# A change to a kernel

A Trainium2 kernel in raw Bass. Each change is traced through the code before it is run; then its result is given, and at the end why.

## The inputs

From the reference program:

~~~python
D_MODEL = 1024
BATCH = 1
SEQ = 512
DEPTH = 1
CTX_LEN = 256
GRID_W = 64
EPS = 1e-6
N_ATTN_HEADS = 8
ATTN_DH = 64
ATTN_DV = 2 * ATTN_DH
ATTN_QK_DIM = N_ATTN_HEADS * 2 * ATTN_DH
ATTN_V_DIM = N_ATTN_HEADS * ATTN_DV
ATTN_SCALE = ATTN_DH ** -0.5
ATTN_QBLOCK = 128
ROPE_THETA = 10000.0
ROPE_AXIS_DIM = ATTN_DH // 2
D_SSD = D_MODEL
SSD_HEADDIM = 64
SSD_HEADS = D_SSD // SSD_HEADDIM
SSD_GROUPS = 4
SSD_HPG = SSD_HEADS // SSD_GROUPS
SSD_STATE = 128
SSD_CONV_W = 3
SSD_CHUNK = 64
XBC_DIM = D_SSD + 2 * SSD_GROUPS * SSD_STATE
IN_SPLITS = (ATTN_QK_DIM, 2 * ATTN_QK_DIM, 2 * ATTN_QK_DIM + ATTN_V_DIM, 2 * ATTN_QK_DIM + ATTN_V_DIM + D_SSD, 2 * ATTN_QK_DIM + ATTN_V_DIM + D_SSD + XBC_DIM, 2 * ATTN_QK_DIM + ATTN_V_DIM + D_SSD + XBC_DIM + 2 * SSD_HEADS)
IN_COLS = IN_SPLITS[-1] + 2 * D_MODEL
N_EXPERTS = 64
EXPERT_FF = 256
SHARED_FF = 256
TOP_K = 8
N_EXPERT_GROUPS = 8
TOPK_GROUPS = 4
ROUTED_SCALE = 2.5
MOE_BLOCK = 128
DEPTH_2 = 2
HEAD_DIM = 64
def setup_inputs(seed=0):
    out = dict(first_inputs(seed))
    for name, value in second_inputs(seed + 1).items():
        if name != "x":
            out[name + "_2"] = value
    return out
def setup_inputs(seed=0):
    import zlib
    import numpy as np
    out = dict(_drawn_inputs(seed))
    spreads = {}
    factors = {'lam_k2': 2.92, 'd_skip': 2.817, 'conv_b_2': 4.95}
    for name, (base, spread) in spreads.items():
        noise = np.random.default_rng([zlib.crc32(name.encode()), seed]).standard_normal(out[name].shape)
        drawn = base * np.exp(spread * noise) if base else spread * noise
        out[name] = jnp.asarray(drawn.astype(out[name].dtype))
    for name, factor in factors.items():
        out[name] = (out[name] * factor).astype(out[name].dtype)
    return out
~~~

## The kernel

This version passes the check below. Parts that the changes do not touch are left out, as marked.

~~~python
import itertools
import numpy as np
import concourse.bass as bass
from concourse import mybir
from contextlib import ExitStack
F32 = mybir.dt.float32
ACT = mybir.ActivationFunctionType
ALU = mybir.AluOpType
AX = mybir.AxisListType.X
P = 128
D = 1024
KD = D // P
SEQ = 512
NT = SEQ // P
CTX = 256
NC = CTX // P
# ... lines 17 to 28 left out
        self.sem, self.n = sem, 0
# ... lines 30 to 46 left out
        self.ps = ctx.enter_context(nc.psum_tensor("banks", [P, 8, GW], F32))
# ... lines 48 to 85 left out
    def sem(self, name):
        self.uid += 1
        s = self.nc.alloc_semaphore(f"{name}_{self.uid}")
        self.sems.append(s)
        return s
# ... lines 91 to 105 left out
        for at, k, w, src in parts:
# ... lines 107 to 153 left out
    def ahead(self, sp, tiles, pairs=()):
# ... lines 155 to 160 left out
        tiles, self.early = tiles[self.early:], 0
# ... lines 162 to 265 left out
        at = (2 * k + v) * P
# ... lines 267 to 320 left out
A_HEADS, A_W = 12, 768
KA = A_W // P
B_HEADS = 16
DH = 64
# ... lines 325 to 327 left out
def dilated_attention(c, triples, pair, tiles):
    nc = c.nc
    J = len(triples)
    with ExitStack() as s:
        room = c.over(c.hT, "joint_room", [P, KD * SEQ], F32)
        pr = room[:, 0:3 * A_W].rearrange("p (i n) -> p i n", i=3)
        prT = c.over(c.hT, "joint_turned", [P, 2, A_W], F32, 3 * A_W)
        top = c.sb(s, "maxima", [P, 3])
        nm = c.sb(s, "minus_max", [P, 3])
        total = c.sb(s, "sums", [P, 3])
# ... lines 338 to 341 left out
        expd = c.sem("jt_exp")
# ... lines 343 to 345 left out
        copied = c.sem("jt_copied")
        summed = c.sem("jt_summed")
# ... lines 348 to 350 left out
        def scores(i):
            return c.ps[:, 2 * (i % 2):2 * (i % 2) + 2].rearrange("p b n -> p (b n)")[:, 0:A_W]
# ... lines 353 to 391 left out
        def _(act):
            for i in range(J + 4):
                if i < J:
                    act.wait_ge(biased, i + 1)
                    nc.scalar.activation(pr[:, i % 3], pr[:, i % 3], ACT.Exp, bias=nm[:, i % 3:i % 3 + 1],
                                         scale=DH ** -0.5, accum_out=total[:, i % 3:i % 3 + 1]).then_inc(expd, 1)
# ... lines 398 to 586 left out
    def square(self, c, act, t, junk):
        c.nc.scalar.activation(junk, c.x[:, t], ACT.Square, scale=1.0 / 32, accum_out=self.mean[:, t:t + 1]).then_inc(self.squared, 1)
    def root(self, c, pool, t):
        at = slice(t, t + 1)
# ... lines 591 to 594 left out
class Turn:
    def __init__(self, c, row, xg, rs, rooted, banks, high, low):
        self.row, self.xg, self.rs, self.rooted, self.banks, self.high, self.low = row, xg, rs, rooted, banks, high, low
# ... lines 598 to 605 left out
    def turn(self, c, pe, t, settle=False):
        pe.wait_ge(self.weighted, t + 1)
        for k in range(KD):
            last = c.nc.tensor.transpose(c.ps[:, self.banks(t, k // 4), (k % 4) * P:(k % 4 + 1) * P], self.xg[:, t % 2, k * P:(k + 1) * P], c.ident[:])
            if k % 4 == 3:
                last.then_inc(self.turned, 1)
            elif settle and k == 0:
                c.split.settle(last)
    def half(self, c, t, h):
        return c.ps[:, self.banks(t, h)].rearrange("p (k n) -> p k n", n=P)
    def high_out(self, c, act, t):
        for h in range(2):
            act.wait_ge(self.turned, 2 * t + h + 1)
            c.nc.scalar.activation(self.high(t, h), self.half(c, t, h), ACT.Copy).then_inc(self.highs, 1)
# ... lines 620 to 623 left out
class Residual:
# ... lines 625 to 632 left out
    def square(self, c, act, t, rows):
        act.wait_ge(self.done, t + 1)
        if t >= 2:
            if rows:
                act.wait_ge(rows.squared, t - 1)
            else:
                act.wait_ge(self.added, t - 1)
        c.nc.scalar.activation(self.ft[:, t % 2].rearrange("p (b n) -> p b n", b=2), self.both(c, t), ACT.Square, scale=1.0 / 32,
                               accum_out=self.mean[:, t:t + 1]).then_inc(self.squared, 1)
    def root(self, c, pool, t):
        at = slice(t, t + 1)
# ... lines 644 to 656 left out
        self.c, self.res, self.rows, self.turn = c, res, rows, turn
    def act(self, act):
        c, res, rows, turn = self.c, self.res, self.rows, self.turn
        def square(t):
            act.wait_ge(res.added, t + 1)
            rows.square(c, act, t, res.ft[:, t % 2])
# ... lines 663 to 686 left out
        c, res, turn = self.c, self.res, self.turn
# ... lines 688 to 701 left out
        c, turn = self.c, self.turn
# ... lines 703 to 718 left out
        c, res, rows, turn = self.c, self.res, self.rows, self.turn
        def square(t):
            act.wait_ge(res.added, t + 1)
            rows.square(c, act, t, res.ft[:, t % 2])
# ... lines 723 to 742 left out
        c, res, turn = self.c, self.res, self.turn
# ... lines 744 to 756 left out
        c, turn, begun = self.c, self.turn, self.begun
# ... lines 758 to 791 left out
        c, res, rows, turn = self.c, self.res, self.rows, self.turn
        def square(t):
            act.wait_ge(res.added, t + 1)
            rows.square(c, act, t, res.ft[:, t % 2])
# ... lines 796 to 808 left out
        c, res, turn = self.c, self.res, self.turn
# ... lines 810 to 842 left out
        rows, turn = rows_of(s, scratch[1])
# ... lines 844 to 881 left out
def ffn(c, l, big, src, gain, next_rows, ahead, early, store, opened, following):
    nc, t = c.nc, c.t
    w_up, w_down = t["w_up_2"][l], t["w_down_2"][l]
    with ExitStack() as s:
# ... lines 886 to 891 left out
        columns = c.sb(s, "tap_columns", [P, 4, 2 * KF])
        conv, bias = columns[:, 0:3], columns[:, 3]
# ... lines 894 to 966 left out
        def _(act):
            def lhs_part(i):
# ... lines 969 to 974 left out
                nc.scalar.activation(parts_of(i)[0], gT[:, first:first + n], ACT.Copy).then_inc(lhs_high, 1)
            c.split.high(c, act)
            for f in range(KF + 1):
# ... lines 978 to 981 left out
                if f < KF:
                    for v in range(2):
# ... lines 984 to 987 left out
                        nc.scalar.activation(a[:, f % 2, v], c.ps[:, 2 * (f % 4) + v], ACT.Identity, scale=conv[:, 2, ch:ch + 1],
                                             bias=bias[:, ch:ch + 1]).then_inc(begun, 1)
# ... lines 990 to 1058 left out
        self.c, self.turn = c, turn
# ... lines 1060 to 1078 left out
class ForgetBeside:
    def __init__(self, c, s, fx, t, lf):
# ... lines 1081 to 1085 left out
        self.ready, self.summed, self.parted = c.sem("forget_ready"), c.sem("forget_summed"), c.sem("forget_parted")
# ... lines 1087 to 1093 left out
    def pe(self, pe, i, left):
# ... lines 1095 to 1100 left out
        if i == 5:
# ... lines 1102 to 1106 left out
            last.then_inc(self.summed, 1)
    def act(self, act, i):
        c, fx = self.c, self.fx
        if i == 3:
            act.wait_ge(self.ready, 1)
            c.nc.scalar.activation(fx.e, fx.e, ACT.Exp, scale=-1.0).then_inc(self.ready, 1)
            act.wait_ge(self.ready, 2)
            c.nc.scalar.activation(fx.e, fx.e, ACT.Ln, bias=1.0).then_inc(self.ready, 1)
        if i == 6:
            act.wait_ge(self.summed, 1)
            c.nc.scalar.activation(fx.chigh[:], c.ps[0:3 * B_HEADS, 4], ACT.Copy).then_inc(self.parted, 1)
# ... lines 1118 to 1139 left out
class FoxRoom:
# ... lines 1141 to 1146 left out
        self.pr = [c.over(big, f"probs{i}", [P, 2, SEQ], F32, at * SEQ) for i, at in enumerate((10, 12, 14, 20))]
# ... lines 1148 to 1157 left out
        at = c.split.highs % 2
# ... lines 1159 to 1164 left out
    def low(self, c, pool, f, to, values, half):
        at = slice(half * CTX, (half + 1) * CTX)
        pool.wait_ge(self.prepared, PREPARED * f + 2)
        c.nc.gpsimd.tensor_tensor(to[f % 2][:, 1, at], values[:, f, at], to[f % 2][:, 0, at].bitcast(F32), ALU.subtract).then_inc(self.prepared, 1)
# ... lines 1169 to 1180 left out
def fox(c, t, room):
    nc = c.nc
    U = KD * NT
    room.more(c)
    pT, qp, kp, pr, vp = room.pT, room.qp, room.kp, room.pr, room.vp
    PB = len(pr)
    own = slice(0, DH), slice(DH, P)
    oT = [c.rounded(room.kT), c.rounded(room.qT)]
    with ExitStack() as s:
        nm = c.sb(s, "minus_max", [P, 2, 2])
        l = c.sb(s, "sums", [P, PB, 2])
        scored = c.sem("fox_scored")
        maxed = c.sem("fox_maxed")
        expd = c.sem("fox_exp")
        normed = c.sem("fox_normed")
        turned = c.sem("fox_turned")
        copied = c.sem("fox_copied")
# ... lines 1198 to 1218 left out
        def _(pe):
            for n in range(U + 3):
                if n < U:
# ... lines 1222 to 1225 left out
                    if n >= 2:
                        pe.wait_ge(expd, 2 * (n - 1))
# ... lines 1228 to 1236 left out
                if j >= 0:
                    f, i = divmod(j, NT)
                    pe.wait_ge(copied, j + 1)
# ... lines 1240 to 1247 left out
                if 0 <= j < U:
                    pe.wait_ge(normed, j + 1)
                    if j:
                        pe.wait_ge(copied, j)
# ... lines 1252 to 1256 left out
        def _(act):
            for n in range(U + 4):
                j = n - 2
                if 0 <= j < U:
# ... lines 1261 to 1264 left out
                    nc.scalar.activation(pT[j % 2][:, :, 0:j % NT + 1].rearrange("p s b n -> p s (b n)"), c.ps[:, 4:6, 0:W], ACT.Copy).then_inc(copied, 1)
                if n < U:
# ... lines 1267 to 1270 left out
                    for z in range(2):
                        nc.scalar.activation(pr[n % PB][:, z, 0:W], c.ps[:, 2 * (n % 2) + z, 0:W], ACT.Exp, bias=nm[:, n % 2, z:z + 1],
                                             accum_out=l[:, n % PB, z:z + 1]).then_inc(expd, 1)
                j = n - 4
                if j >= 0 and j % NT == NT - 1:
                    f = j // NT
                    act.wait_ge(headed, j + 1)
                    nc.scalar.activation(oT[0][:, f], c.ps[:, 6 + f % 2], ACT.Copy).then_inc(highed, 1)
# ... lines 1279 to 1281 left out
        def _(dve):
            for n in range(U + 4):
                if n < U:
                    dve.wait_ge(scored, n + 1)
                    if n >= 2:
                        dve.wait_ge(expd, 2 * (n - 1))
                    nc.vector.tensor_reduce(nm[:, n % 2], c.ps[:, 2 * (n % 2):2 * (n % 2) + 2, 0:(n % NT + 1) * P], AX, ALU.max, negate=True).then_inc(maxed, 1)
                j = n - 1
                if 0 <= j < U:
                    W = (j % NT + 1) * P
                    dve.wait_ge(expd, 2 * (j + 1))
# ... lines 1293 to 1305 left out
def block2(c, out, y_dram, acc):
# ... lines 1307 to 1314 left out
    with ExitStack() as s2:
# ... lines 1316 to 1340 left out
        with ExitStack() as s:
# ... lines 1342 to 1346 left out
            with ExitStack() as sa:
# ... lines 1348 to 1378 left out
                for cc in range(4):
                    own = slice(cc * P, (cc + 1) * P)
                    for hd in range(4):
# ... lines 1382 to 1384 left out
                        triples.append(dict(
                            scores=[(0, SEQ, wide[0], wide[1]), (SEQ, P, near[0], near[1][:, own]), (SEQ + P, P, far[0], far[1][:, own])],
                            mask=mask[:, cc],
                            values=[(p0, [(b, value(hd, b)) for b in range(NT)]), (p0, [(NT, value(hd + 4, cc))]), (p0, [(NT + 1, value(hd + 8, cc))])]))
# ... lines 1389 to 1495 left out
    row = (np.arange(SEQ) // 64).astype(np.float32)
# ... lines 1497 to 1511 left out
TC = NC + NT
# ... lines 1513 to 1556 left out
def front(c, h, hc, low, lowc, lam, cond, subln, ssd_gain, yT, xt, btok, bT, cT, taps, bias, loads, conv_first):
    nc, t = c.nc, c.t
    flat = lambda a: a[:].rearrange("p a b -> p (a b)")
    with ExitStack() as s:
# ... lines 1561 to 1567 left out
        columns = spare[:, 0:COLUMNS]
# ... lines 1569 to 1584 left out
        summed, lifted, rooted = c.sem("fr_summed"), c.sem("fr_lifted"), c.sem("fr_rooted")
# ... lines 1586 to 1628 left out
            def turn(i):
                pe.wait_ge(scaled, i + 1)
                if i >= 2:
                    pe.wait_ge(taken_v, i - 1)
                    pe.wait_ge(taken_a, i - 1)
                for k in range(KD):
                    last = nc.tensor.transpose(c.ps[:, 4 + 2 * (i % 2) + k // 4, (k % 4) * P:(k % 4 + 1) * P], xs[:, i % 2, k * P:(k + 1) * P], c.ident[:])
                    if k % 4 == 3:
                        last.then_inc(turned, 1)
# ... lines 1638 to 1662 left out
        def _(act):
            def square(i):
                if i:
                    act.wait_ge(summed, i)
                nc.scalar.activation(sq, src[i], ACT.Square, scale=1.0 / 32, accum_out=ss[:, i:i + 1]).then_inc(summed, 1)
            def take(i):
                act.wait_ge(turned, 2 * i + 2)
                nc.scalar.activation(place(i, 1), bank(i, 1), ACT.Copy).then_inc(taken_a, 1)
            def high(k):
                m = mcol[k // 4][:, :, k % 4]
                nc.scalar.activation(h[0][:, k], low[:, k], ACT.Identity, scale=m[:, 0, 0:1], bias=m[:, 1, 0:1]).then_inc(highs, 1)
                nc.scalar.activation(hc[0][:, k], lowc[:, k], ACT.Identity, scale=m[:, 0, 1:2], bias=m[:, 1, 1:2]).then_inc(highs, 1)
# ... lines 1675 to 1686 left out
            act.wait_ge(taken_v, TC)
            act.wait_ge(taken_a, TC)
# ... lines 1689 to 1692 left out
            nc.scalar.activation(le, le, ACT.Exp).then_inc(lamd, 1)
# ... lines 1694 to 1698 left out
        def _(pool):
            for n, (a, z) in enumerate(((0, 2), (2, NT), (NT, TC))):
                pool.wait_ge(summed, z)
# ... lines 1702 to 1706 left out
        def _(dve):
            L = lambda ins: c.vlink(dve, ins)
            def scale(i):
# ... lines 1710 to 1773 left out
            dve.wait_ge(taken_v, TC)
            dve.wait_ge(taken_a, TC)
# ... lines 1776 to 1794 left out
def ssd(c, s0, w_in, h, hc, xt, yT, drow, first):
# ... lines 1796 to 1818 left out
        at = (g * NT + tile) * GP
        return mm3(c, early_z[:, at:at + GP], [a[:, k, tile * P:(tile + 1) * P] for a in h], [a[:, k] for a in z_weights[g]], k == 0, k == KD - 1)
    with ExitStack() as s:
        btok = c.sb(s, "B_tokens", [P, TC, SSD_G * P], lined=False)
        with ExitStack() as b:
            taps = c.sb(b, "taps", [P, 3, 16])
            bias = c.sb(b, "conv_bias", [P, 16])
# ... lines 1826 to 1836 left out
            first(btok, bT, cT, taps, bias, loads, conv_tiles(w_in))
            conv_project(c, w_in, h, hc, xt, bT, cT, btok, taps, bias, yT[:].rearrange("p k n -> p (k n)"))
# ... lines 1839 to 1847 left out
            with ExitStack() as bb:
                z = c.sb(bb, "z", [P, TC, 2 * SSD_H])
# ... lines 1850 to 1861 left out
                summed = c.sem("dt_summed")
# ... lines 1863 to 1868 left out
                def _(pe):
# ... lines 1870 to 1875 left out
                    for tile in range(TC):
# ... lines 1877 to 1881 left out
                    for half in range(2):
# ... lines 1883 to 1886 left out
                        last.then_inc(summed, 1)
# ... lines 1888 to 1897 left out
                def _(act):
                    c.split.high(c, act)
                    nc.scalar.activation(arow[:], arow[:], ACT.Exp).then_inc(step, 1)
                    c.split.high(c, act)
                    c.split.high(c, act)
                    for n, (bank, a, z1) in enumerate(((3, 0, CTX), (2, CTX, CTX + SEQ))):
                        act.wait_ge(across, n + 1)
                        nc.scalar.activation(raw[:, a:z1], c.ps[0:2 * SSD_H, bank, 0:z1 - a], ACT.Copy).then_inc(rawed, 1)
                    act.wait_ge(step, 2)
                    nc.scalar.activation(dt[:], dt[:], ACT.Exp, scale=-1.0).then_inc(step, 1)
                    act.wait_ge(step, 3)
                    nc.scalar.activation(dt[:], dt[:], ACT.Ln, bias=1.0).then_inc(step, 1)
                    act.wait_ge(step, 6)
                    nc.scalar.activation(z[:], z[:], ACT.Ln).then_inc(step, 1)
                    for n in range(2):
                        act.wait_ge(summed, n + 1)
                        nc.scalar.activation(ex[:, 3 * n:3 * n + 3], c.ps[:, 1 + n, 0:18 * SSD_H], ACT.Exp)
                    act.wait_ge(turned, 1)
                    nc.scalar.activation(sums, c.ps[0:96, 3].rearrange("p (t n) -> p t n", n=P), ACT.Copy)
                @block.vector
                def _(dve):
# ... lines 1919 to 1923 left out
                    c.vlink(dve, nc.vector.tensor_tensor(z[:], c.ps[:, 0, 0:TC * 32].rearrange("p (t h) -> p t h", h=32),
                                                         dbias[:].unsqueeze(1).to_broadcast([P, TC, 32]), ALU.add))
# ... lines 1926 to 1929 left out
                    nc.vector.tensor_tensor(da[:], dt[:], arow[:].unsqueeze(1).to_broadcast([P, TC, 32]), ALU.mult).then_inc(step, 1)
                    nc.vector.tensor_scalar(z[:], dt[:], TINY, None, ALU.max).then_inc(step, 1)
        c.split.kept = None
        units = [(tile, g) for pair in ((0, 2), (1, 3)) for tile in range(NT) for g in pair]
        heads4 = lambda a: a.rearrange("p (h q) -> p h q", q=SSD_P)
        def rows_of(i):
            tile, g = units[i]
            return xt[:, tile + NC, g * GP:(g + 1) * GP]
        with ExitStack() as b:
# ... lines 1939 to 1955 left out
            def _(act):
# ... lines 1957 to 1959 left out
                for i in range(len(plan)):
# ... lines 1961 to 1963 left out
                    for hd in range(POOL_HEADS, SSD_H):
                        at = slice(hd * SSD_P, (hd + 1) * SSD_P)
                        last = nc.scalar.activation(to[:, at], rows[:, at], ACT.Copy, scale=weights[:, hd:hd + 1])
                    last.then_inc(weighted[1], 1)
                    if i == 0:
                        act.wait_ge(termed, 1)
                        nc.scalar.activation(building_r, c.ps[:, 7], ACT.Copy).then_inc(rounded, 1)
                    if i == 3:
                        act.wait_ge(split, 1)
                        for hd in range(HG):
                            nc.scalar.activation(exponents[:, :, hd], terms, ACT.Identity, scale=column(MOVES + hd), bias=column(STAYS + hd))
                    if i == 4:
                        for d in range(2):
                            nc.scalar.activation(own[:, :, d * P:(d + 1) * P], terms, ACT.Identity, scale=column(OWN + d), bias=column(ONE + d))
# ... lines 1978 to 2046 left out
    with ExitStack() as s:
        E = c.sb(s, "decays_of_pairs", [P, 3, 2, HG, P])
# ... lines 2049 to 2055 left out
        expd = c.sem("so_exp")
# ... lines 2057 to 2067 left out
        U = len(units)
        late = [g >= 2 for _, g in units]
        lates = lambda i: sum(late[0:i])
        @block.gpsimd
        def _(pool):
            for i in range(U + 2):
                if i < U:
                    tile, g = units[i]
# ... lines 2076 to 2090 left out
        def _(pe):
            for i in range(U + 1):
                if i < U:
                    tile, g = units[i]
# ... lines 2095 to 2121 left out
                if i < U and late[i]:
                    if tile == 0:
                        w = [a.rearrange("p (k n) -> p k n", n=GP) for a in c.split.take(pe)]
                    pe.wait_ge(expd, i + 1)
# ... lines 2126 to 2131 left out
        def _(act):
            def square(j):
                act.wait_ge(gated, j + 1)
                if j:
                    act.wait_ge(squared, j)
                nc.scalar.activation(sq[:], rows_of(j), ACT.Square, scale=1.0 / 16, accum_out=rs[:, j:j + 1]).then_inc(squared, 1)
            for i in range(U):
                tile, g = units[i]
                b = 4 * (i % 2)
                act.wait_ge(decayed, i + 1)
                nc.scalar.activation(E[:, i % 3].rearrange("p d h n -> p (d h n)"), c.ps[:, b + 1:b + 3].rearrange("p b n -> p (b n)"), ACT.Exp).then_inc(expd, 1)
# ... lines 2143 to 2153 left out
        def _(dve):
            L = lambda ins: c.vlink(dve, ins)
            c.split.low(c, dve)
            for i in range(U + 1):
                j = i - 1
                if i:
                    tile, g = units[j]
# ... lines 2161 to 2173 left out
                if i < U:
                    dve.wait_ge(expd, i + 1)
# ... lines 2176 to 2212 left out
def conv_project(c, w_in, h, hc, xt, bT, cT, btok, taps, bias, scratch):
    nc = c.nc
    N = 16
    ALL = CTX + SEQ
    parts = lambda i: ((0, CTX), (CTX, ALL)) if i < 12 else ((CTX, ALL),)
    with ExitStack() as s:
        c.split.buffers(c, s)
        ua, xf = (scratch[:, i * 2 * ALL:(i + 1) * 2 * ALL].rearrange("p (i n) -> p i n", n=ALL) for i in range(2))
# ... lines 2221 to 2238 left out
        def _(pe):
            for i in range(N + 1):
# ... lines 2241 to 2248 left out
                if i and i - 1 < 12:
# ... lines 2250 to 2254 left out
                    for tile in range(TC):
# ... lines 2256 to 2262 left out
        def _(act):
            c.split.high(c, act)
            for i in range(N + 2):
                if i + 1 < N:
                    c.split.high(c, act)
                if i < N:
# ... lines 2269 to 2271 left out
                    for a, z in parts(i):
                        last = nc.scalar.activation(ua[:, i % 2, a:z], bank(i, a), ACT.Identity, scale=taps[:, 1, i:i + 1], bias=bias[:, i:i + 1])
# ... lines 2274 to 2279 left out
                if i and i - 1 < 12:
                    j = i - 1
                    act.wait_ge(turned, j + 1)
                    nc.scalar.activation(tokens(j, 4, 6), c.ps[:, 5 + 2 * (j % 2), 0:2 * P].rearrange("p (t n) -> p t n", n=P), ACT.Copy).then_inc(taken_a, 1)
# ... lines 2284 to 2304 left out
def diff_attention(c, w_in, h, hc, lam, o_low, o_parts, gcol, hc_flat):
    nc, t = c.nc, c.t
    ALL = CTX + SEQ
    with ExitStack() as s:
        second = [a[:, 4:8].rearrange("p k n -> p (k n)") for a in o_parts]
        scratch = c.gate[:].rearrange("p i d -> p (i d)")
        with ExitStack() as sa:
# ... lines 2312 to 2319 left out
            for hh in range(2):
                with ExitStack() as sh:
                    qT = c.sb(sh, "qT", [P, 4, SEQ])
                    kT = c.sb(sh, "kT", [P, 4, ALL])
                    v = c.sb(sh, "v", [P, TC, GW])
# ... lines 2325 to 2328 left out
                    kh = xr[:, 0:4 * ALL].rearrange("p (h n) -> p h n", n=ALL)
                    qp = xr[:, 4 * ALL:4 * D].rearrange("p (i x n) -> p i x n", i=4, x=2)
# ... lines 2331 to 2338 left out
                    def work(out, rope, f, context, scale=1.0):
                        return dict(m=P, n=CTX if context else SEQ, out=out, rope=rope, scale=scale,
# ... lines 2341 to 2354 left out
                    for n in range(2):
                        jobs.append(([(KD, FT2, cols(w_in, V0 + hh * GW + n * FT2, FT2))], [token_work(tile, n) for tile in range(TC)]))
# ... lines 2357 to 2360 left out
                    if hh == 0:
                        following = [[(KD, FT2, cols(w_in, c0 + GW + n * FT2, FT2))] for c0 in (Q0, K0) for n in range(2)]
                        c.split.lend(second)
                    else:
                        following = merge_tiles(c)
                        c.split.lend(hc_flat)
                    diff_units(c, hh, qT, qp, kh, kl, v, o_low, o_parts, lam, gcol, scratch, following, opened[hh])
    return opened[1]
def diff_units(c, hh, qT, qp, kh, kl, v, o_low, o_parts, lam, gcol, scratch, following, opened):
    nc = c.nc
    ALL = CTX + SEQ
    units = [(tile, h) for tile in range(NT) for h in range(4)]
    U = len(units)
    halves_of = slice(0, 64), slice(64, P)
    with ExitStack() as s:
        pr = c.sb(s, "probs", [P, 3, 2, ALL])
        prT = scratch[:, 0:2 * ALL].rearrange("p (i t n) -> p i t n", i=2, t=TC)
        sq = scratch[:, 2 * ALL:2 * ALL + P]
        ob = scratch[:, 2 * ALL + P:2 * ALL + 4 * P].rearrange("p (i n) -> p i n", n=P)
        o_high, o_low_r = o_parts
        mx = c.sb(s, "minus_maxima", [P, 2, 2])
        ls = c.sb(s, "sums", [P, 3, 2])
        rl = c.sb(s, "one_over_sums", [P, 4, 2])
        ratio = c.sb(s, "ratios", [P, 2])
        ss = c.sb(s, "sum_squares", [P, 4 * NT])
        parted = c.sem("du_q_parted")
        scored = c.sem("du_scored")
        closed = c.sem("du_shared_bank_closed")
        maxed = c.sem("du_maxed")
        expd = c.sem("du_exp")
        mixed = c.sem("du_mixed")
        turned, turned_end = c.sem("du_turned"), c.sem("du_turned_last_tiles")
        copied, copied_end = c.sem("du_copied"), c.sem("du_copied_last_tiles")
        summed = c.sem("du_summed")
        squared = c.sem("du_squared")
        boxed = c.sem("du_boxed")
        lifted, rooted, scaled = c.sem("du_lifted"), c.sem("du_rooted"), c.sem("du_scaled")
        out_turned, out_full, out_high = c.sem("du_out_turned"), c.sem("du_out_full"), c.sem("du_out_high")
        out_low = c.sem("du_out_low")
        block = s.enter_context(nc.Block())
        def place(to, j):
            tile, h = units[j]
            return to[:, 4 * hh + h, tile * P:(tile + 1) * P]
        @block.sync
        def _(sp):
            c.split.ahead(sp, following)
        def scores(i):
            return c.ps[:, 3 * (i % 2):3 * (i % 2) + 3].rearrange("p b n -> p (b n)")
        steps = [(v2, k) for v2 in range(2) for k in range(KD - 1)]
        OPENS = {U: steps[0:5], U + 1: steps[5:10], U + 2: steps[10:]}
        @block.gpsimd
        def _(pool):
            def root(j):
                at = slice(j, j + 1)
                pool.wait_ge(parted, 2 * min(j + 6, U))
# ... lines 2416 to 2422 left out
            def parts(i):
                tile, h = units[i]
                if i >= 4:
                    pool.wait_ge(scored, i - 3)
                if i >= 6:
                    pool.wait_ge(rooted, i - 5)
                if i >= 9:
                    pool.wait_ge(out_low, i - 8)
                tok = slice(tile * P, (tile + 1) * P)
                if i:
                    pool.wait_ge(parted, 2 * i)
                nc.gpsimd.tensor_copy(qp[:, i % 4, 0], qT[:, h, tok]).then_inc(parted, 1)
                pool.wait_ge(parted, 2 * i + 1)
                nc.gpsimd.tensor_tensor(qp[:, i % 4, 1], qT[:, h, tok], qp[:, i % 4, 0].bitcast(F32), ALU.subtract).then_inc(parted, 1)
            for i in range(U + 8):
                if i < U:
                    parts(i)
                if 0 <= i - 5 < U:
                    root(i - 5)
                if i >= 8:
                    low(i - 8)
        @block.tensor
        def _(pe):
            def scores_of(i, part):
                h = units[i][1]
                near, far = ((0, 0, 512), (0, 512, ALL)), ((1, 0, 256), (1, 256, ALL))
                order = [(near[0], 0), (far[0], 0), (far[0], 1), (near[0], 1), (far[0], 2), (far[1], 0),
                         (near[0], 2), (far[1], 1), (near[1], 0), (near[1], 1), (far[1], 2), (near[1], 2)]
                for (m, a, z), n in order[6 * part:6 * part + 6]:
                    r = halves_of[m]
                    if (m, a, n) == (0, 512, 0):
                        pe.wait_ge(closed, i + 1)
                    q, k = ((0, kh), (0, kl), (1, kh))[n]
                    last = nc.tensor.matmul(scores(i)[:, m * ALL + a:m * ALL + z], qp[r, i % 4, q], k[r, h, a:z], start=n == 0, stop=n == 2)
                    if (m, a, n) == (1, 0, 2):
                        last.then_inc(closed, 1)
                return last
            def turn(j, tiles):
                for b in tiles:
                    last = nc.tensor.transpose(c.ps[:, 6 + b // 4, (b % 4) * P:(b % 4 + 1) * P], pr[:, j % 3, 0, b * P:(b + 1) * P], c.ident[:])
                return last
            def turn_out(m):
                pe.wait_ge(scaled, m + 1)
                nc.tensor.transpose(c.ps[:, 7, 3 * P:4 * P], ob[:, m % 3], c.ident[:]).then_inc(out_turned, 1)
            for i in range(U + 6):
                j = i - 3
                if 0 <= j < U:
                    pe.wait_ge(mixed, j + 1)
                    turn(j, range(0, 4)).then_inc(turned, 1)
                if i < U:
                    pe.wait_ge(parted, 2 * i + 2)
                    if i >= 2:
                        pe.wait_ge(expd, 2 * (i - 1))
                    scores_of(i, 0)
                if 0 <= j < U:
                    if j:
                        pe.wait_ge(boxed, j)
                    if j >= 4:
                        pe.wait_ge(out_full, j - 3)
                    turn(j, range(4, 6)).then_inc(turned_end, 1)
                if i < U:
                    scores_of(i, 1).then_inc(scored, 1)
                elif i in OPENS:
                    if i == U:
                        pe.wait_ge(expd, 2 * (U - 1))
                        opened.take(c, pe)
                    for v2, k in OPENS[i]:
                        opened.step(c, v2, k)
                if j >= U:
                    pe.wait_ge(boxed, U)
                    pe.wait_ge(out_full, j - 3)
                    turn_out(j - 3)
                elif j >= 0:
                    h = units[j][1]
                    pe.wait_ge(copied_end, j + 1)
                    if j >= 3:
                        turn_out(j - 3)
                    pe.wait_ge(copied, j + 1)
                    for b in range(TC):
                        last = nc.tensor.matmul(c.ps[:, 7, 2 * P:3 * P], prT[:, j % 2, b], v[:, b, h * P:(h + 1) * P], start=b == 0, stop=b == TC - 1)
                    last.then_inc(summed, 1)
        @block.scalar
        def _(act):
            def take_out(m):
                act.wait_ge(out_turned, m + 1)
                nc.scalar.activation(place(o_low, m), c.ps[:, 7, 3 * P:4 * P], ACT.Copy, scale=gcol[:]).then_inc(out_full, 1)
            def high_out(m):
                act.wait_ge(out_full, m + 1)
                nc.scalar.activation(place(o_high, m), place(o_low, m), ACT.Copy).then_inc(out_high, 1)
            def square(m):
                act.wait_ge(boxed, m + 1)
                nc.scalar.activation(sq, ob[:, m % 3], ACT.Square, scale=P ** -0.5, accum_out=ss[:, m:m + 1]).then_inc(squared, 1)
            for i in range(1, U + 7):
                j, e = i - 3, i - 1
                if 0 <= j < U:
                    act.wait_ge(turned, j + 1)
                    if j >= 2:
                        act.wait_ge(summed, j - 1)
                    nc.scalar.activation(prT[:, j % 2, 0:4].rearrange("p t n -> p (t n)"), c.ps[:, 6], ACT.Copy).then_inc(copied, 1)
                if 1 <= j <= U:
                    square(j - 1)
                if j >= 4:
                    high_out(j - 4)
                if 0 <= j < U:
                    act.wait_ge(turned_end, j + 1)
                    nc.scalar.activation(prT[:, j % 2, 4:6].rearrange("p t n -> p (t n)"), c.ps[:, 7, 0:2 * P], ACT.Copy).then_inc(copied_end, 1)
                if e < U:
                    act.wait_ge(maxed, e + 1)
                    if e >= 3:
                        act.wait_ge(turned_end, e - 2)
                    for m in range(2):
                        nc.scalar.activation(pr[:, e % 3, m], scores(e)[:, m * ALL:(m + 1) * ALL], ACT.Exp, bias=mx[:, e % 2, m:m + 1],
                                             accum_out=ls[:, e % 3, m:m + 1]).then_inc(expd, 1)
                if 0 <= j < U:
                    act.wait_ge(summed, j + 1)
                    if j >= 3:
                        act.wait_ge(out_turned, j - 2)
                    nc.scalar.activation(ob[:, j % 3], c.ps[:, 7, 2 * P:3 * P], ACT.Copy, scale=rl[:, j % 4, 0:1]).then_inc(boxed, 1)
                if 3 <= j < U + 3:
                    take_out(j - 3)
                if i == U - 4:
                    c.split.high_ahead(c, act)
        @block.vector
        def _(dve):
            L = lambda ins: c.vlink(dve, ins)
            for i in range(1, U + 5):
                e, k, m = i - 1, i - 2, i - 5
                if e < U:
                    dve.wait_ge(scored, e + 1)
                    if e >= 2:
                        dve.wait_ge(expd, 2 * (e - 1))
                    nc.vector.tensor_reduce(mx[:, e % 2], scores(e).rearrange("p (m n) -> p m n", n=ALL), AX, ALU.max, negate=True).then_inc(maxed, 1)
                if 0 <= k < U:
                    dve.wait_ge(expd, 2 * k + 2)
                    if k >= 4:
                        dve.wait_ge(squared, k - 3)
                    L(nc.vector.reciprocal(rl[:, k % 4], ls[:, k % 3]))
                    L(nc.vector.scalar_tensor_tensor(ratio[:, k % 2:k % 2 + 1], rl[:, k % 4, 1:2], lam[:], ls[:, k % 3, 0:1], ALU.mult, ALU.mult))
                    nc.vector.scalar_tensor_tensor(pr[:, k % 3, 0], pr[:, k % 3, 1], ratio[:, k % 2:k % 2 + 1], pr[:, k % 3, 0], ALU.mult, ALU.add).then_inc(mixed, 1)
                if m >= 0:
                    dve.wait_ge(rooted, m + 1)
                    nc.vector.tensor_scalar(ob[:, m % 3], ob[:, m % 3], ss[:, m:m + 1], None, ALU.mult).then_inc(scaled, 1)
                if i == U - 3:
                    c.split.low_ahead(c, dve)
def merge_tiles(c):
    t = c.t
# ... lines 2569 to 2571 left out
def merge(c, w_in, h, yT, o_parts, cond, early, opened):
    nc, t = c.nc, c.t
    with ExitStack() as s:
        mT = c.sb(s, "mergedT", [P, KD, SEQ])
        x_back = c.sem("x_back")
        with ExitStack() as b:
# ... lines 2578 to 2676 left out
            def _(act):
                c.split.high(c, act)
                c.split.high(c, act)
                for high, _, values in y_halves:
                    nc.scalar.activation(high, values, ACT.Copy).then_inc(y_high, 1)
# ... lines 2682 to 2693 left out
                for n, at in enumerate(pieces):
                    if n == 2:
                        act.wait_ge(left, KD)
                    nc.scalar.activation(o_parts[0][:, at], mT[:, at], ACT.Copy).then_inc(m_high, 1)
# ... lines 2698 to 2701 left out
            def _(dve):
# ... lines 2703 to 2718 left out
                def finish(q):
# ... lines 2720 to 2726 left out
                    elif q == 2:
# ... lines 2728 to 2738 left out
                for i in range(KD):
                    c.split.low(c, dve)
                    if i == 0:
                        for n, (high, low, values) in enumerate(y_halves):
                            dve.wait_ge(y_high, n + 1)
                            nc.vector.tensor_tensor(low, values, high.bitcast(F32), ALU.subtract).then_inc(y_low, 1)
# ... lines 2745 to 2778 left out
TABLE = MOST_BLOCKS + 8
# ... lines 2780 to 2789 left out
def experts(c, s, h_dram, table, y_dram, acc, early):
# ... lines 2791 to 2797 left out
    two = lambda name, shape, dt=F32: [c.sb(s, f"{name}{p}", shape, dt) for p in range(2)]
# ... lines 2799 to 2820 left out
    bias, small, iota = carve([E]), carve([64 + 8]), carve([TABLE])
# ... lines 2822 to 2828 left out
    at = used[0]
# ... lines 2830 to 2854 left out
        for v, (w, sem) in enumerate(((gate_w, gate_in), (up_w, up_in))):
# ... lines 2856 to 2858 left out
    def ahead(sp):
        for i, m in enumerate((0, 3, 4)):
            sp.dma_start(tri[:, i], t["tri"][m]).then_inc(landed, 16)
        sp.dma_start(bias, t["router_bias"].to_broadcast([P, E])).then_inc(landed, 16)
# ... lines 2863 to 2884 left out
    logits, scored, turned, copied, stored = (c.sem(f"ro_{n}") for n in ("logits", "scored", "turned", "copied", "stored"))
    kept, logits_turned, ranked = c.sem("ro_logits_kept"), c.sem("ro_logits_turned"), c.sem("ro_ranked")
    chosen, counted, blocked, summed, compared, numbered = (c.sem(f"ro_{n}") for n in ("chosen", "counted", "blocked", "summed", "compared", "numbered"))
# ... lines 2888 to 2903 left out
    with ExitStack() as sb:
# ... lines 2905 to 2909 left out
        def _(sp):
# ... lines 2911 to 2926 left out
            for tile in range(NT):
                sp.wait_ge(copied, 2 * tile + 2)
# ... lines 2929 to 2958 left out
        def _(pool):
# ... lines 2960 to 3022 left out
            for j in range(N + 3):
                if 6 <= j + 2 < N:
                    next_gather(j + 2)
                elif N - 2 <= j < N:
# ... lines 3027 to 3064 left out
        def _(pe):
# ... lines 3066 to 3090 left out
            for tile in range(NT):
# ... lines 3092 to 3094 left out
                if tile >= 2:
                    pe.wait_ge(copied, 2 * tile - 2)
# ... lines 3097 to 3111 left out
            mm1(c.ps[0:E, 0, 6 * E:6 * E + 1], tri[0:E, LE, 0:E], nbw[:, 0:1], start=True, stop=True).then_inc(summed, 1)
            shared_up(0, 1).then_inc(sh_up, 1)
            pe.wait_ge(copied, 2 * NT)
# ... lines 3115 to 3217 left out
        def _(act):
            x_bank = c.ps[:, 5:7].rearrange("p b (k n) -> p (b k) n", n=P)
            y_bank = c.ps[:, 3:5].rearrange("p b n -> p (b n)")
            def round_gate_up(n):
# ... lines 3222 to 3224 left out
                for v, landed in enumerate((gate_in, up_in)):
                    act.wait_ge(landed[i], 16 * (n // SETS + 1))
                    nc.scalar.activation(gu_high[n % 2][:, v], gu[i][:, v], ACT.Copy).then_inc(gu_rounded, 1)
            def round_down(n):
# ... lines 3229 to 3231 left out
                nc.scalar.activation(wd_high[n % 2][:], wd[n % SETS], ACT.Copy).then_inc(d_rounded, 1)
            def round_x(n):
# ... lines 3234 to 3236 left out
                nc.scalar.activation(x_high[n % 2][:], x_bank, ACT.Copy).then_inc(x_rounded, 1)
            def round_hid(n):
# ... lines 3239 to 3241 left out
                nc.scalar.activation(hid_high[n % 2][:], c.ps[:, 2, 0:2 * P].rearrange("p (k n) -> p k n", n=P), ACT.Copy).then_inc(hid_rounded, 1)
            def x_left_half(p):
                nc.scalar.activation(x_all[p][:, 0:4], c.ps[:, 5].rearrange("p (k n) -> p k n", n=P), ACT.Copy).then_inc(l_x_left[p], 2)
            by_row = ht[:].rearrange("p t (r q) -> p t q r", r=KD)
            act.wait_ge(logits, 1)
            nc.scalar.activation(by_expert, c.ps[0:E, 0], ACT.Copy).then_inc(kept, 1)
            act.wait_ge(logits_turned, 1)
            nc.scalar.activation(sg.rearrange("p t e -> p (t e)"), c.ps[:, 1, 0:NT * E], ACT.Sigmoid).then_inc(scored, 1)
            for tile in range(NT):
                act.wait_ge(turned, tile + 1)
                for b in range(2):
                    nc.scalar.activation(by_row[:, tile, b * 64:(b + 1) * 64], c.ps[:, TURNED_AT[tile] + b].rearrange("p (q r) -> p q r", r=KD), ACT.Copy).then_inc(copied, 1)
# ... lines 3254 to 3257 left out
            for tile in range(NT):
# ... lines 3259 to 3263 left out
                nc.scalar.activation(acc[:, tile], c.ps[:, b:b + 2].rearrange("p b n -> p (b n)"), ACT.Copy).then_inc(evicted, 1)
            round_x(1)
            for n in range(N + 1):
# ... lines 3267 to 3283 left out
                if n:
# ... lines 3285 to 3292 left out
                    nc.scalar.activation(y[m % 2][:], y_bank, ACT.Copy, scale=tab[:, m, 1:2].bitcast(F32)).then_inc(y_ready, 1)
# ... lines 3294 to 3300 left out
            with act.Fori(0, n, 2) as i:
# ... lines 3302 to 3305 left out
                for p in range(2):
# ... lines 3307 to 3309 left out
                    nc.scalar.activation(y[p][:], c.ps[:, 3 - 3 * p:5 - 3 * p].rearrange("p b n -> p (b n)"), ACT.Copy, scale=give[p][:, 1:2].bitcast(F32)).then_inc(l_y_ready[p], 2)
# ... lines 3311 to 3314 left out
        def _(dve):
# ... lines 3316 to 3381 left out
            dve.wait_ge(summed, 1)
# ... lines 3383 to 3458 left out
def combine_norm(c, y_dram, acc, turn, rows, load_row, ahead, room):
    nc = c.nc
    HALF = TOP_K // 2
    with ExitStack() as s:
# ... lines 3463 to 3468 left out
        halved, summed, totalled = c.sem("co_halved"), c.sem("co_summed"), c.sem("co_totalled")
# ... lines 3470 to 3476 left out
        def _(sp):
            for t in range(NT):
                for half in range(2):
                    u = 2 * t + half
                    if t >= 2:
                        sp.wait_ge(halved if half else summed, t - 1)
# ... lines 3483 to 3490 left out
        def _(pe):
            def add(t):
# ... lines 3493 to 3504 left out
                last.then_inc(summed, 1)
# ... lines 3506 to 3522 left out
        def _(act):
            def square(t):
                act.wait_ge(totalled, t + 1)
                if t:
                    act.wait_ge(squared, t)
                nc.scalar.activation(junk[:], acc[:, t], ACT.Square, scale=1.0 / 32, accum_out=mean[:, t:t + 1]).then_inc(squared, 1)
# ... lines 3529 to 3558 left out
        def _(dve):
# ... lines 3560 to 3566 left out
            def total(t):
                dve.wait_ge(summed, t + 1)
# ... lines 3569 to 3646 left out
~~~

## The check

Each version is built for the chip and then run in the instruction-level simulator with its race detector on. The run must end, and the outputs must be finite and agree with the reference within bounds. A version can fail by a data race, a semaphore race, a deadlock, NaN or inf, wrong values, a read of memory that it has not written, or a refusal by the build. The simulator fills memory that was never written with NaN and refuses most reads of bytes that still belong to an earlier tile. The race detector takes semaphore waits and drains, with what follows from them, as order. Queue order serves between TensorE's matmuls and transposes, except in the row-tile case below; on another engine it does not order a compute instruction's write after an earlier compute instruction's read, whatever the distance. It also counts as data races, when nothing orders them, two engines on one PSUM bank and 32-partition quadrant, reads included; two matmuls from different row tiles of one tiling mode into one bank and quadrant; and two Pool instructions in which different Q7 cores both read or both write the same 16 partitions, the cores being counted from each operand's start partition. A wait on an engine's compute instruction covers its earlier compute instructions. Most reads of SBUF or PSUM bytes last written under another tensor's name are refused, padding included.

## Change 1, to the kernel above

~~~diff
--- before.py
+++ after.py
@@ -2385,7 +2385,6 @@
         ss = c.sb(s, "sum_squares", [P, 4 * NT])
         parted = c.sem("du_q_parted")
         scored = c.sem("du_scored")
-        closed = c.sem("du_shared_bank_closed")
         maxed = c.sem("du_maxed")
         expd = c.sem("du_exp")
         mixed = c.sem("du_mixed")
@@ -2450,12 +2449,8 @@
                          (near[0], 2), (far[1], 1), (near[1], 0), (near[1], 1), (far[1], 2), (near[1], 2)]
                 for (m, a, z), n in order[6 * part:6 * part + 6]:
                     r = halves_of[m]
-                    if (m, a, n) == (0, 512, 0):
-                        pe.wait_ge(closed, i + 1)
                     q, k = ((0, kh), (0, kl), (1, kh))[n]
                     last = nc.tensor.matmul(scores(i)[:, m * ALL + a:m * ALL + z], qp[r, i % 4, q], k[r, h, a:z], start=n == 0, stop=n == 2)
-                    if (m, a, n) == (1, 0, 2):
-                        last.then_inc(closed, 1)
                 return last
             def turn(j, tiles):
                 for b in tiles:
~~~

### Trace

1. The diff, in order.
 - Hunk 1 deletes the allocation `closed = c.sem("du_shared_bank_closed")` in `diff_units`.
 - Hunk 2, inside `scores_of`, deletes `pe.wait_ge(closed, i + 1)` before the matmul `(0, 512, 0)`, and `.then_inc(closed, 1)` on the matmul `(1, 0, 2)`. Buffers concerned: the three PSUM banks `scores(i)`, operands `qp`, `kh`, `kl`. No shape, slot or address changes.

2. Is any use of `closed` left? In the printed body of `diff_units`, the name occurs only at the three deleted places. `last` is still assigned by each matmul and returned, so `scores_of(i, 1).then_inc(scored, 1)` still has its instruction. No other engine waits on `closed`, so no count is left unreachable. This closes as far as names and hangs go.

3. What does the wait separate? `scores(i)` flattens banks `3*(i%2)` to `3*(i%2)+2`, of 512 fp32 each; `ALL` = 256 + 512 = 768. For i = 0:
 - `near[0]` = (0, 0, 512): columns 0 to 512, bank 0.
 - `near[1]` = (0, 512, 768): columns 512 to 768, bank 1, low half.
 - `far[0]` = (1, 0, 256): columns 768 to 1024, bank 1, high half.
 - `far[1]` = (1, 256, 768): columns 1024 to 1536, bank 2.
 So bank 1 is written by `near[1]` and `far[0]`, over disjoint columns but all 128 partitions, that is the same four quadrants.

4. Are those from different row tiles? `r = halves_of[m]`: m = 0 takes partitions 0 to 63 of `qp` and `k`, m = 1 takes 64 to 127. The contraction is 64 rows, starting at partition 0 or 64. By the Trainium skill's TensorE page the row position follows from where the operands start in SBUF, so these are two row tiles of one mode. Both outputs have M = 128, starting at partition 0, so the column position is the same.

5. The order for i = 0. Part 0 issues near[0]·0, far[0]·0, far[0]·1, near[0]·1, far[0]·2, far[1]·0. Part 1 issues near[0]·2, far[1]·1, near[1]·0, near[1]·1, far[1]·2, near[1]·2. The last `far[0]` is entry 4; the first `near[1]` is entry 8. The removed increment was on entry 4 and the removed wait before entry 8, value i + 1 = 1 for unit 0. That pair made the one explicit order across the row tiles in bank 1.

6. Does another wait stand between entries 4 and 8? Between the two parts the loop has `if 0 <= j < U:` with `boxed`, `out_full` waits and `turn(j, range(4, 6))`. At i = 0, j = -3, so the branch is skipped; also at i = 1 and 2. The preceding `parted` and `expd` waits lie before part 0 and order nothing after entry 4. Entries 5 to 7 carry no semaphore wait. So for units 0, 1 and 2 nothing but queue order lies between.

7. A middle trip, i = 5: j = 2, with `pe.wait_ge(boxed, 2)` between the parts. `boxed` 2 comes from unit 1's copy on ScalarE, which depends on earlier PE work (`summed` 2), not on unit 5's `far[0]`. The transposes use banks 6 and 7 over the full array, without a wait on entry 4. At the last score trip, i = 15, j = 12: the waits are `boxed` 12 and `out_full` 9, again for older units. The gap is therefore present in every trip.

8. Could queue order suffice? The Trainium skill's PSUM page says that different row tiles may not access the same bank at the same time and that software must synchronise them; it records error 1004 at four or more fp32 columns, and here there are 256. The TensorE page states that matmuls complete in program order, but row-tiled ones run concurrently, which is not a separation in time. The check likewise lets queue order serve except across row tiles.

9. Accumulation flags: `start` of near[1]·0 clears bits for bank 1 after far[0]·2, which is already the last of its group, so the issue-order accumulation is unharmed. The reuse of bank 1 by unit i + 2 is behind `expd` at 2*(i+1), which follows both groups. These places close.

10. Forecast: far[0] and near[1] write one bank and all its quadrants from row tiles 0 and 64 without order, from unit 0 on any schedule. Values in issue order would be right, and nothing hangs, so the first report is expected from the race detector as a PSUM data race.

Verdict before the run: it fails with a data race (chance of passing: 4 in 100).

### Result

The version failed with a data race.

~~~text
PsumBankConflict: PSUM bank conflict (core 0): PE WRITE(banks) and the earlier PE WRITE(banks) both use PSUM bank 1, partitions 0-31, and nothing orders them: the earlier instruction is PE instruction #2246 and engine PE is only synchronized with PE instructions through #2241. PSUM collision: two Tensor Engine matmuls from different row tiles (stationary operands at SBUF partitions 64 and 0, tiling mode 64x128) write the same PSUM bank quadrant (partitions 0-127 and 0-127) without ordering. The PE array runs different row tiles of one tiling mode concurrently; on trn2 this is NRT error 1004 (PSUM_COLLISION) at 4 or more fp32 columns per matmul and silently wrong sums at 1-2 columns.
Prior Instruction I-4495 :  PE Matmult out=[dt.float32@banks_set+768:[[4096, 128], [1, 256]]] in=[dt.float32r@x_tok_r_156_3415_set+262144:[[4096, 64], [1, 256]], dt.float32r@x_tok_r_156_3415_set+265344:[[4096, 64], [1, 128]]] start_tensor_calc=False stop_tensor_calc=True tile_size=(64, 128) tile_position=(64, 0) 
Current Instruction I-4499 :  PE Matmult out=[dt.float32@banks_set+512:[[4096, 128], [1, 256]]] in=[dt.float32r@x_tok_r_156_3415_set+512:[[4096, 64], [1, 256]], dt.float32r@x_tok_r_156_3415_set+3072:[[4096, 64], [1, 128]]] start_tensor_calc=True stop_tensor_calc=False tile_size=(64, 128) tile_position=(0, 0) 
~~~

## Why change 1 failed

Another version passed the same check. Against the failing version (the hunks that bear on the fault; 3 others are left out):

~~~diff
--- before.py
+++ after.py
@@ -2385,6 +2385,7 @@
         ss = c.sb(s, "sum_squares", [P, 4 * NT])
         parted = c.sem("du_q_parted")
         scored = c.sem("du_scored")
+        closed = c.sem("du_shared_bank_closed")
         maxed = c.sem("du_maxed")
         expd = c.sem("du_exp")
         mixed = c.sem("du_mixed")
@@ -2449,8 +2450,12 @@
                          (near[0], 2), (far[1], 1), (near[1], 0), (near[1], 1), (far[1], 2), (near[1], 2)]
                 for (m, a, z), n in order[6 * part:6 * part + 6]:
                     r = halves_of[m]
+                    if (m, a, n) == (0, 512, 0):
+                        pe.wait_ge(closed, i + 1)
                     q, k = ((0, kh), (0, kl), (1, kh))[n]
                     last = nc.tensor.matmul(scores(i)[:, m * ALL + a:m * ALL + z], qp[r, i % 4, q], k[r, h, a:z], start=n == 0, stop=n == 2)
+                    if (m, a, n) == (1, 0, 2):
+                        last.then_inc(closed, 1)
                 return last
             def turn(j, tiles):
                 for b in tiles:
~~~

In `scores_of`, `near[1]` writes columns 512 to 768 of `scores(i)` and `far[0]` writes 768 to 1024. For unit 0 both lie in bank 1, on all 128 partitions. `halves_of[m]` puts their operands at partitions 0 and 64, so they are different row tiles.

I-4495 (`banks`+768, `stop` set, operands at 64) is the last `far[0]` matmul. I-4499 (+512, `start` set, operands at 0) is the first `near[1]` matmul, four entries later in `order`. The change deleted the only order between them: `.then_inc(closed, 1)` on `(1, 0, 2)` and `pe.wait_ge(closed, i + 1)` before `(0, 512, 0)`.

The deciding rule is in the Trainium skill's PSUM page and in the message: row tiles of one mode may not access a bank at the same time, and software must order them. Hunks 1 and 2 of the repair bring the semaphore back. It is a real cure: the increment sits on the producing matmul and fires at its completion.

Chip harm is unclear and not run. At 256 columns an actual overlap would mean error 1004. However, the 512-column `near[0]` matmul issued between the two uses I-4499's row tile, so an overlap in time is not established.

The trace in hindsight. Steps 4 to 6 decided it: row tiles 64 and 0, entries 4 and 8 of `order`, and no wait between them in unit 0. The message names exactly that pair, in bank 1.

One side remark is false. Step 7 says of the work between the two parts "The transposes use banks 6 and 7". The call there is `turn(j, range(4, 6))`, where `6 + b // 4` gives bank 7 only; bank 6 is written by `turn(j, range(0, 4))` before part 0. The finding does not rest on it.

The result settles step 8's doubt about queue order for the checker. It does not show that the two matmuls overlap on a chip.

To carry over. When a semaphore that TensorE both raises and waits on is removed, work out the start partitions of the operands and the banks of the outputs on each side. If different row tiles of one mode share a bank and quadrant, queue order does not replace the wait.
